# A change to a kernel

A Trainium2 kernel in raw Bass. Each change is traced through the code before it is run; then its result is given, and at the end why.

## The inputs

From the reference program:

~~~python
D_MODEL = 2048
BATCH = 1
SEQ = 512
DEPTH = 1
DEC_BATCH = 8
DEC_SEQ = 16
PAST_LEN = 256
CHUNK = 64
D_MIX = D_MODEL
D_A = D_MIX // 2
D_B = D_MIX - D_A
A_HEADS = 4
A_DV = D_A // A_HEADS
A_DQK = A_DV // 2
QK_W = 2 * A_HEADS * A_DQK
CONV_W = 4
B_GROUP = 16
B_GROUPS = D_B // B_GROUP
B_STATE = 64
D_FF = -(-8 * D_MODEL // (3 * 256)) * 256
N_IN = QK_W + 2 * D_A + 2 * A_HEADS + D_B
EPS = 1e-6
kernel_name = 'hymba_mlstm_s5_stream_step'
~~~

The reference program's inputs, by name, type and shape:

~~~text
x_prompt: float32 [1, 512, 2048]
x_sample: float32 [8, 16, 2048]
state_conv: float32 [1, 8, 3, 1024]
state_mlstm_c: float32 [1, 8, 4, 256, 128]
state_mlstm_n: float32 [1, 8, 4, 128]
state_mlstm_m: float32 [1, 8, 4]
state_s5_re: float32 [1, 8, 64, 64]
state_s5_im: float32 [1, 8, 64, 64]
g_pre_mix: float32 [1, 2048]
w_in: float32 [1, 2048, 4104]
w_conv: float32 [1, 4, 1024]
b_conv: float32 [1, 1024]
b_igate: float32 [1, 4]
b_fgate: float32 [1, 4]
g_mh: float32 [1, 1024]
s5_lam_re: float32 [1, 64, 64]
s5_lam_im: float32 [1, 64, 64]
s5_log_dt: float32 [1, 64]
s5_b_re: float32 [1, 64, 64, 16]
s5_b_im: float32 [1, 64, 64, 16]
s5_c_re: float32 [1, 64, 16, 64]
s5_c_im: float32 [1, 64, 16, 64]
s5_d: float32 [1, 1024]
w_glu: float32 [1, 1024, 1024]
b_glu: float32 [1, 1024]
w_out: float32 [1, 2048, 2048]
g_post_mix: float32 [1, 2048]
g_pre_ffn: float32 [1, 2048]
w_gate: float32 [1, 2048, 5632]
w_up: float32 [1, 2048, 5632]
w_down: float32 [1, 5632, 2048]
g_post_ffn: float32 [1, 2048]
~~~

## The kernel

This version passes the check below. Parts that the changes do not touch are left out, as marked.

~~~python
from contextlib import ExitStack
import numpy as np
import concourse.bass as bass
from concourse import mybir
from concourse.alu_op_type import AluOpType as ALU
F32 = mybir.dt.float32
F32R = mybir.dt.float32r
ACT = mybir.ActivationFunctionType
AX = mybir.AxisListType
P = 128
D = 2048
KT = D // P
SEQ, NB, DSEQ = 512, 8, 16
TT = (SEQ + NB * DSEQ) // P
T = TT * P
HALF = T // 2
SAMPLE = SEQ // P
H, DV, DQK = 4, 256, 128
VA1 = DV + 1
QK = 2 * H * DQK
DA = H * DV
DB = D - DA
CONV = 4
HIST = CONV - 1
G, GI, NS = 64, 16, 64
PAIRS = G // 2
FR = P // GI
STEPS = T // FR
PSTEPS = SEQ // FR
BP = 4
BLOCKS = PAIRS // BP
DFF = 5632
FB = 512
NFB = DFF // FB
EPS = 1e-6
UNIT = 2048
U_S5, U_QK, U_V, U_OG = 0, 8, 16, 24
U_GLU, U_OUT, U_FFN = 32, 36, 52
N_UNITS = U_FFN + 12 * NFB
COL_V, COL_OG, COL_GATE, COL_U = QK, QK + DA, QK + 2 * DA, QK + 2 * DA + 2 * H
MASKED = -1.0e30
ROUND = 12582912.0
TWO_PI = 2.0 * np.pi
# ... lines 44 to 46 left out
KB = 1024
GP = 12
GW = GP * (KT - 1) + P
R_CONV, R_BCONV, R_BGLU, R_GMH, R_S5D, R_HIST = 0, 4, 5, 6, 7, 8
NROWS = R_HIST + NB * HIST
def build(nc, a, o):
    base = nc.sbuf_base + (-nc.sbuf_base) % 32
    CONST, RING, R1, R2 = 0, 7 * KB, 55 * KB, 135 * KB
    def at(name, shape, offset, dtype=F32):
        return nc.alloc_sbuf_tensor_at(name, shape, dtype, offset=base + offset)
    place = [CONST]
    def const(name, shape, dtype=F32):
        t = at(name, shape, place[0], dtype)
        place[0] += -(-int(np.prod(shape[1:])) * 4 // 32) * 32
        assert place[0] <= 7 * KB, place[0]
        return t
# ... lines 63 to 66 left out
    conv_tail = const("conv_tail", [P, 8, 27])
    diag16 = const("diag16", [P, GI])
    n0 = const("n0", [P, NB, H])
    n_new = const("n_new", [P, NB, H])
    exp_neg_m = const("exp_neg_m", [P, TT, H])
    stat = const("stat", [P, 8, 20])
    bgate = const("bgate", [36, 1])
    m0s = const("m0s", [4, NB])
    decay = const("decay", [P, H, NB])
    vec = const("vec", [P, NROWS])
    raw = [at(f"raw{s}", [P, UNIT], RING + 8 * KB * s) for s in range(2)]
    w_hi = [at(f"w_hi{s}", [P, UNIT], RING + 16 * KB + 8 * KB * s, F32R) for s in range(2)]
    w_lo = [at(f"w_lo{s}", [P, UNIT], RING + 32 * KB + 8 * KB * s, F32R) for s in range(2)]
# ... lines 80 to 113 left out
    Q = R1 + 42 * KB + 256
# ... lines 115 to 126 left out
    s5_io = at("s5_io", [P, 2, 2, P], RING + 46 * KB)
# ... lines 128 to 155 left out
    mix = at("mix", [P, TT, D], R2)
    g_post = at("g_post", [P, D], R2 + 40 * KB)
    g_ffn = at("g_ffn", [P, D], R2 + 48 * KB)
    xres = [at(f"xres{s}", [P, D], place) for s, place in
            enumerate((R2 + 56 * KB, R2 + 64 * KB, RING + 32 * KB, RING + 40 * KB))]
# ... lines 161 to 169 left out
    def dram(name, shape):
        return nc.dram_tensor(name, shape, F32, kind="Internal").ap()
# ... lines 172 to 179 left out
    with ExitStack() as ctx:
        psum = ctx.enter_context(nc.psum_tensor("psum", [P, 8, 512], F32))
        def sem(name):
            return ctx.enter_context(nc.semaphore(name))
        raw_loaded = [sem(f"raw_loaded{s}") for s in range(2)]
        hi_ready, lo_ready = sem("hi_ready"), sem("lo_ready")
        pe_done = sem("pe_done")
# ... lines 187 to 189 left out
        ssq_ready, mean_ready, root_ready = sem("ssq_ready"), sem("mean_ready"), sem("root_ready")
# ... lines 191 to 200 left out
        tok_evac = sem("tok_evac")
# ... lines 202 to 207 left out
        u_loaded, s5_in = [sem(f"u_loaded{s}") for s in range(2)], sem("s5_in")
# ... lines 209 to 239 left out
        ha_stored, hrow_loaded = ([sem(f"ha_stored{s}") for s in range(2)],
                                  [sem(f"hrow_loaded{s}") for s in range(2)])
        oat_done, oat_hi, oat_lo = sem("oat_done"), sem("oat_hi"), sem("oat_lo")
        gate_ready, ob_first, ob_ready, ob_hi, ob_lo = (
            sem("gate_ready"), sem("ob_first"), sem("ob_ready"), sem("ob_hi"), sem("ob_lo"))
        gp_loaded, xr_loaded = sem("gp_loaded"), [sem(f"xr_loaded{s}") for s in range(4)]
        mix_normed, xr_ready, xr_stored = (
            sem("mix_normed"), sem("xr_ready"), [sem(f"xr_stored{s}") for s in range(4)])
        acc_zero, sg_ready, hid_ready, h_hi_ready, h_lo_ready = (
            sem("acc_zero"), sem("sg_ready"), sem("hid_ready"), sem("h_hi_ready"), sem("h_lo_ready"))
        last_loaded, ff_normed = sem("last_loaded"), sem("ff_normed")
        y_by_pool, y_by_dve = sem("y_by_pool"), sem("y_by_dve")
        res_stored = sem("res_stored")
        def step_slices(tile):
            if tile < SAMPLE:
                return a["x_prompt"][0, P * tile:P * (tile + 1), :]
            return a["x_sample"].rearrange("b t d -> (b t) d")
        w_in, w_glu, w_out = a["w_in"][0], a["w_glu"][0], a["w_out"][0]
        w_gate, w_up, w_down = a["w_gate"][0], a["w_up"][0], a["w_down"][0]
        def cols_of(w, col, width=P):
            return w[:, bass.ds(col, width)].rearrange("(k p) n -> p k n", p=P)
        def rows_of(w, row, col):
            return w[bass.ds(row, 4 * P), bass.ds(col, 512)].rearrange("(k p) n -> p k n", p=P)
        def as_unit(t, k):
            return t[:].rearrange("p (k n) -> p k n", k=k)
        def streams(t):
            return t[:, HIST + SEQ:].rearrange("p (b s) -> p b s", b=NB)
        def powers(eng, after, dst, tmp, first, matrix, pairs, sign):
            n = pairs.stop - pairs.start
            shape = [P, n, FR, GI]
            lr, li = (lbp[:, r, pairs, first:first + FR].unsqueeze(3).to_broadcast(shape) for r in range(2))
            xr, xi = (matrix[:, r, pairs, :].unsqueeze(2).to_broadcast(shape) for r in range(2))
            re, im = (dst[:, r, :, :].rearrange("p q (k i) -> p q k i", k=FR) for r in range(2))
            t = tmp[:].rearrange("p q (k i) -> p q k i", k=FR)
            add, sub = (ALU.add, ALU.subtract) if sign > 0 else (ALU.subtract, ALU.add)
            eng.tensor_tensor(re, lr, xr, ALU.mult)
            after(eng.tensor_tensor(t, li, xi, ALU.mult))
            after(eng.tensor_tensor(re, re, t, add))
            eng.tensor_tensor(im, lr, xi, ALU.mult)
            after(eng.tensor_tensor(t, li, xr, ALU.mult))
            return eng.tensor_tensor(im, im, t, sub)
        def input_powers(eng, after, k):
            return powers(eng, after, bpw[k % 2], btmp[k % 2], 0, bbar, slice(BP * k, BP * (k + 1)), -1)
        PIPE = [(stage, k - lag) for k in range(TT + 2) for stage, lag in (("sums", 0), ("split", 1))
                if 0 <= k - lag < TT]
        PIPE2 = [(stage, k - lag) for k in range(TT + 2)
                 for stage, lag in (("mix", 0), ("hidden", 1), ("split", 2)) if 0 <= k - lag < TT]
        s5_c = {0: a["s5_c_re"], 1: a["s5_c_im"]}
        s5_b = {0: a["s5_b_re"], 1: a["s5_b_im"]}
        s5_state = {0: a["state_s5_re"], 1: a["state_s5_im"]}
        ON_POOL, ON_DVE = (0, 2), (1, 3, 4)
        N_SMALL = 18
        block = ctx.enter_context(nc.Block())
        OUT_SMALL = 9
        def store_y(sp, t):
            dst = (o["y_prompt"][0, P * t:P * (t + 1), :] if t < SAMPLE else
                   o["y_sample"].rearrange("b t d -> (b t) d"))
            if t in ON_POOL:
                sp.wait_ge(y_by_pool, ON_POOL.index(t) + 1)
            else:
                sp.wait_ge(y_by_dve, ON_DVE.index(t) + 1)
            sp.dma_start(dst, xlast[t][:]).then_inc(res_stored, 16)
        @block.sync
        def _(sp):
            def load(n, s, src, k):
                sp.wait_ge(lo_ready, n - 1)
                sp.dma_start(as_unit(raw[s], k), src).then_inc(raw_loaded[s], 16)
            for t in (1, 3):
                sp.dma_start(xrow[t][:], step_slices(t)).then_inc(x_loaded[t], 16)
            for s in range(2):
                sp.dma_start(as_unit(raw[s], KT), cols_of(w_in, COL_U + P * s)).then_inc(raw_loaded[s], 16)
            with sp.Fori(1, 4) as i:
                for j in range(2):
# ... lines 313 to 322 left out
                for j in range(4):
                    load(4 * i + (U_V + j), j % 2, rows_of(w_in, 4 * P * j, 512 * i + COL_V), 4)
            def load_cpw(k):
                sp.dma_start(cpw[k % 2][:], cpw_dram[k]).then_inc(cpw_loaded[k % 2], 16)
            sp.wait_ge(cpw_stored, 16 * 2 * BLOCKS)
            sp.wait_ge(pe_done, 5 * U_GLU)
            load_cpw(0)
            for h in range(2):
                for r in range(FR):
                    sp.dma_start(u_in[GI * (7 - r):GI * (8 - r), G // 2 * h:G // 2 * (h + 1), :],
                                 u_dram[DB // 2 * h:DB // 2 * (h + 1), STEPS * r:STEPS * (r + 1)]
                                 .rearrange("(g i) c -> i g c", i=GI)).then_inc(u_loaded[h], 16)
            load_cpw(1)
            for r in range(2):
                sp.dma_start(s5_io[:, r, :, :],
                             s5_state[r][0].rearrange("b (a g) p -> (b a) (g p)", g=2)
                             .rearrange("(q x) p -> x q p", q=2)).then_inc(s5_in, 16)
            for k in range(BLOCKS):
                if k + 2 < BLOCKS:
                    sp.wait_ge(k_done, k + 1)
                    load_cpw(k + 2)
                sp.wait_ge(k_ready, 2 * k + 2)
                sp.dma_start(k_dram[k], kpad[k % 2][:]).then_inc(k_stored[k % 2], 16)
            def head_state(x, h, v):
                return x[0, :, h].rearrange("b (v p) d -> v p b d", v=2)[v]
            def load_c0(h):
                for v in range(2):
                    sp.dma_start(c0n[h % 2][:, v, :, :], head_state(a["state_mlstm_c"], h, v)
                                 ).then_inc(c0_loaded[h % 2], 16)
            def load_toep(k):
                sp.wait_ge(k_stored[k % 2], 16 * (k // 2 + 1))
                for r in range(FR):
                    sp.dma_start(toep[k % 4][GI * r:GI * (r + 1), :, :],
                                 k_dram[k].rearrange("(g j) c -> j g c", j=GI)[:, :, GI * r:GI * r + P]
                                 ).then_inc(toep_loaded[k % 4], 16)
            def load_og(t):
                sp.dma_start(og_in[t % 2][:].rearrange("p h v -> p (h v)"), og_dram[P * t:P * (t + 1), :]
                             ).then_inc(og_loaded[t % 2], 16)
# ... lines 361 to 388 left out
            def load_hrow(t):
                sp.dma_start(hrow[t % 2][:], ha_dram[P * t:P * (t + 1), :]).then_inc(hrow_loaded[t % 2], 16)
            def load_z(k):
                sp.wait_ge(y_stored[k % 2], 16 * FR * (k // 2 + 1))
                if k >= 2:
                    sp.wait_ge(z_loaded[k % 2], 16 * (k // 2))
                sp.dma_start(z[:, k, :], y_dram[P * k:P * (k + 1), :]).then_inc(z_loaded[k % 2], 16)
# ... lines 396 to 419 left out
            for t in range(4):
                if t + 2 < TT and t < 2:
                    sp.wait_ge(oat_done, 2 * t + 2)
                    load_hrow(t + 2)
                if t == 1:
                    sp.wait_ge(oat_done, 6)
                    load_hrow(4)
                if t < 2:
                    load(U_GLU + 2 + t, t % 2, cols_of(w_glu, 256 * (t + 2), 256), 8)
                else:
                    load(U_OUT + t - 2, t % 2, rows_of(w_out, 4 * P * (t - 2), 0), 4)
            for j in range(2, 4):
                load(U_OUT + j, j % 2, rows_of(w_out, 4 * P * j, 0), 4)
            with sp.Fori(1, 4) as i:
                for j in range(4):
                    load(4 * i + (U_OUT + j), j % 2, rows_of(w_out, 4 * P * j, 512 * i), 4)
            for s in range(2):
                sp.dma_start((g_post, g_ffn)[s][:], a[("g_post_mix", "g_pre_ffn")[s]].broadcast_to((P, D))
                             ).then_inc(gp_loaded, 16)
            for t in range(TT):
                if t == 2:
                    load(U_FFN, 0, cols_of(w_gate, 0), KT)
                    load(U_FFN + 1, 1, cols_of(w_up, 0), KT)
                if t == 2:
                    sp.wait_ge(pe_done, 5 * U_FFN)
                if t < 4:
                    sp.dma_start(xres[t][:], step_slices(t)).then_inc(xr_loaded[t], 16)
            for t in range(TT):
                sp.wait_ge(xr_ready, t + 1)
                sp.dma_start(x_dram[P * t:P * (t + 1), :], xres[t % 4][:]).then_inc(xr_stored[t % 4], 16)
                if t == 0:
                    sp.wait_ge(normed, TT + 1)
                    sp.wait_ge(xr_stored[0], 16)
                    sp.dma_start(xres[0][:], step_slices(4)).then_inc(xr_loaded[0], 16)
            for j in range(2, 8):
                load(U_FFN + j, j % 2, cols_of((w_gate, w_up)[j % 2], P * (j // 2)), KT)
            for j in range(4):
                load(U_FFN + 8 + j, j % 2, rows_of(w_down, 0, 512 * j), 4)
            with sp.Fori(1, NFB) as i:
# ... lines 459 to 461 left out
                for j in range(4):
                    load(12 * i + (U_FFN + 8 + j), j % 2, rows_of(w_down, FB * i, 512 * j), 4)
            sp.wait_ge(pe_done, 5 * (N_UNITS - 4))
            sp.dma_start(g_last[:], a["g_post_ffn"].broadcast_to((P, D))).then_inc(gp_loaded, 16)
            for s in range(4):
                sp.wait_ge(xr_stored[s], 32 if s == 0 else 16)
# ... lines 468 to 473 left out
        def _(pe):
            PARTS = ((0, 0), (0, 1), (1, 0))
            def transpose_rows(src, first):
                for q in range(4):
                    n = first + q
                    if n >= 4:
                        pe.wait_ge(tr_lo, n - 3)
                    for k in range(4):
                        m = pe.transpose(psum[:, q, P * k:P * (k + 1)],
                                         src[:, P * (4 * q + k):P * (4 * q + k + 1)], ident[:])
                    m.then_inc(tr_done, 1)
            def channel_unit(slot, bank, rows, kts=KT, part=0, rows_ready=None):
                w = (w_hi[slot], w_lo[slot])
                width = UNIT // kts
# ... lines 488 to 498 left out
                return m
            def row_unit(slot, rows, k0, first, last):
                w = (w_hi[slot], w_lo[slot])
                for t in range(TT):
                    for k in range(4):
                        for wp, rp in PARTS:
                            m = pe.matmul(psum[:, t, :], rows[rp][:, k0 + k, P * t:P * (t + 1)],
                                          w[wp][:, 512 * k:512 * (k + 1)],
                                          start=(first and k == 0 and wp == 0 and rp == 0),
                                          stop=(last and k == 3 and wp == 1))
                    m.then_inc(pe_done, 1)
            xt = (xt_hi, xt_lo)
            pe.wait_ge(const_ready, 3)
# ... lines 512 to 528 left out
            for j in range(2):
                pe.wait_ge(lo_ready, j + 1)
                channel_unit(j, 2 * j, xt).then_inc(pe_done, 5)
            with pe.Fori(1, 4) as i:
                for j in range(2):
                    pe.wait_ge(lo_ready, 2 * i + (j + 1))
                    pe.wait_ge(bank_free, 2 * i + (j - 1))
                    channel_unit(j, 2 * j, xt).then_inc(pe_done, 5)
            pe.wait_ge(gate_w_ready, 2)
            pe.wait_ge(small_ev, 2)
# ... lines 539 to 551 left out
            with pe.Fori(0, 4) as i:
                for j in range(2):
                    pe.wait_ge(lo_ready, 2 * i + (U_QK + j + 1))
                    pe.wait_ge(bank_free, 2 * i + (U_QK + j - 1))
                    channel_unit(j, 2 * j, xt).then_inc(pe_done, 5)
            pe.wait_ge(bank_free, 16)
            for j in range(4):
                pe.wait_ge(lo_ready, U_V + j + 1)
                row_unit(j % 2, xt, 4 * j, j == 0, j == 3)
            with pe.Fori(1, 4) as i:
                pe.wait_ge(tok_evac, 5 * i)
                for j in range(4):
                    pe.wait_ge(lo_ready, 4 * i + (U_V + j + 1))
# ... lines 565 to 569 left out
            m.then_inc(tail_done, 1)
            pe.wait_ge(s5_in, 32)
            for r in range(2):
                for q in range(2):
# ... lines 574 to 576 left out
            pe.wait_ge(tail_ev, 1)
            pe.wait_ge(tok_evac, 20)
            pe.wait_ge(s5_state_in, 2)
            def transpose_input(k):
                pe.wait_ge(bpw_ready[k % 2], k // 2 + 1)
                if k:
                    pe.wait_ge(bwt_ready, k)
                for r in range(2):
                    for q in range(BP):
                        m = pe.transpose(psum[:, 6 + r, P * q:P * (q + 1)], bpw[k % 2][:, r, q, :], ident[:])
                m.then_inc(bwt_done, 1)
# ... lines 588 to 736 left out
            def mlstm_to_channels(t):
                pe.wait_ge(hrow_loaded[t % 2], 16 * (t // 2 + 1))
                for q in range(2):
                    n = 2 * t + q
                    if n >= 4:
                        pe.wait_ge(oat_lo, n - 3)
                    for k in range(4):
                        m = pe.transpose(psum[:, 4 + n % 4, P * k:P * (k + 1)],
                                         hrow[t % 2][:, P * (4 * q + k):P * (4 * q + k + 1)], ident[:])
                    m.then_inc(oat_done, 1)
# ... lines 747 to 777 left out
            BANKS = [q % 8 if q < 16 else q - 12 for q in range(20)]
# ... lines 779 to 813 left out
        def _(act):
            chained = [0]
            def after(ins):
                chained[0] += 1
                ins.then_inc(act_chain, 1)
                act.wait_ge(act_chain, chained[0])
            def split(half, s):
                act.wait_ge(raw_loaded[s], 16 * half + 16)
                act.wait_ge(pe_done, 10 * half + (5 * s - 5))
                act.activation(w_hi[s][:], raw[s][:], ACT.Copy).then_inc(hi_ready, 1)
# ... lines 824 to 827 left out
            def small(dst, src):
                n_small[0] += 1
                act.dma_start(dst, src).then_inc(small_loaded, 16)
# ... lines 831 to 847 left out
            def rms_sums(n, src, scratch):
                act.activation(scratch, src, ACT.Square, accum_out=stat[:, 0, n:n + 1]).then_inc(ssq_ready, 1)
                act.wait_ge(mean_ready, n + 1)
                act.activation(stat[:, 2, n:n + 1], stat[:, 1, n:n + 1], ACT.Sqrt).then_inc(root_ready, 1)
            def tile_hi(dst, t, first):
                for q in range(4):
                    act.wait_ge(tr_done, first + q + 1)
                    act.activation(dst[:, 4 * q:4 * q + 4, P * t:P * (t + 1)],
                                   psum[:, q, :].rearrange("p (k n) -> p k n", k=4),
                                   ACT.Copy).then_inc(tr_hi, 1)
            for stage, t in PIPE:
# ... lines 859 to 863 left out
                if t == 0:
                    act.dma_start(xrow[0][:], step_slices(4)).then_inc(x_loaded[0], 16)
                if t in (2, 3):
                    act.wait_ge(raw_loaded[t - 2], 16)
# ... lines 868 to 885 left out
            with act.Fori(0, 4) as i:
                for j in range(2):
                    act.wait_ge(pe_done, 10 * i + (5 * j + 5))
                    act.wait_ge(u_stored[j], 16 * i + 16)
                    act.activation(u_out[j][:, :, 0:40],
# ... lines 891 to 912 left out
            with act.Fori(0, 4) as i:
                for j in range(2):
                    act.wait_ge(pe_done, 10 * i + (5 * (U_QK + j) + 5))
                    act.wait_ge(conv_read, 2 * i + (j + 1))
                    buf = conv_in[j]
# ... lines 918 to 929 left out
            with act.Fori(0, 2) as i:
                for j in range(4):
                    if j == 3:
                        for t in range(TT):
                            act.wait_ge(pe_done, 20 * i + (5 * (U_V + 3) + t + 1))
                            act.activation(va[:, t, bass.ds(2 * i, 2), 0:DV],
                                           psum[:, t, :].rearrange("p (h v) -> p h v", h=2),
                                           ACT.Copy).then_inc(tok_evac, 1)
                    split(2 * i + (U_V // 2 + 1 + j // 2), j % 2)
            for c in range(2):
                for j in range(4):
                    if j == 3:
                        for t in range(TT):
                            n = TT * c + t
                            act.wait_ge(pe_done, 5 * (U_OG + 4 * c + 3) + t + 1)
                            if n >= 2:
                                act.wait_ge(og_stored[n % 2], 16 * (n // 2))
                            act.activation(og_out[n % 2][:], psum[:, t, :], ACT.Sigmoid).then_inc(tok_evac, 1)
                            act.wait_ge(tok_evac, 10 + n + 1)
                            act.dma_start(og_dram[P * t:P * (t + 1), 512 * c:512 * (c + 1)],
                                          og_out[n % 2][:]).then_inc(og_stored[n % 2], 16)
# ... lines 951 to 991 left out
            def head_sums(t):
                act.wait_ge(num_evac, H * (t + 1))
                for h in range(H):
                    m = act.activation(sq_out[:], hraw[t % 2][:, h, 0:DV], ACT.Square,
                                       accum_out=stat[:, 4, 4 * t + h:4 * t + h + 1])
                    if h < H - 1:
                        after(m)
                m.then_inc(oa_sums, 1)
                act.wait_ge(oa_mean, t + 1)
                act.activation(stat[:, 6, 4 * t:4 * t + 4], stat[:, 5, 4 * t:4 * t + 4],
                               ACT.Sqrt).then_inc(oa_root, 1)
            def store_ha(t):
                act.wait_ge(oa_ready, t + 1)
                act.dma_start(ha_dram[P * t:P * (t + 1), :], og_in[t % 2][:].rearrange("p h v -> p (h v)")
                              ).then_inc(ha_stored[t % 2], 16)
# ... lines 1007 to 1052 left out
            for r in range(2):
                act.dma_start(o[("s5re_p", "s5im_p")[r]][0, 0].rearrange("(a g) p -> a (g p)", g=2),
                              s5p_out[:, r, :]).then_inc(out_stored, 16)
                act.dma_start(o[("s5re_s", "s5im_s")[r]][0].rearrange("b (a g) p -> (b a) (g p)", g=2)
                              .rearrange("(q x) p -> x q p", q=2), s5_io[:, r, :, :]).then_inc(out_stored, 16)
            def z_part(c):
                if 0 <= c < BLOCKS:
                    act.wait_ge(z_loaded[c % 2], 16 * (c // 2 + 1))
                    act.activation(z[:, c, :], z[:, c, :], ACT.Gelu_apprx_tanh).then_inc(z_ready, 1)
                if c >= 1:
                    act.wait_ge(z_ready, c)
                    act.activation(z_hi[:, c - 1, :], z[:, c - 1, :], ACT.Copy).then_inc(z_hi_ready, 1)
# ... lines 1065 to 1078 left out
            def mlstm_tile(t):
                for q in range(2):
                    n = 2 * t + q
                    act.wait_ge(oat_done, n + 1)
                    for k in range(4):
                        m = act.activation(ot_hi[:, 4 * q + k, P * t:P * (t + 1)],
                                           psum[:, 4 + n % 4, P * k:P * (k + 1)], ACT.Copy,
                                           scale=chan[:, 4 * q + k, R_GMH:R_GMH + 1])
                    m.then_inc(oat_hi, 1)
            mlstm_tile(0)
            mlstm_tile(1)
            for j in range(4):
                for c in range(2):
                    n = 2 * j + c
                    act.wait_ge(pe_done, 5 * (U_GLU + j) + 2 + 3 * c)
                    act.activation(psum[:, 2 * c:2 * c + 2, 0:HALF], psum[:, 2 * c:2 * c + 2, 0:HALF],
                                   ACT.Sigmoid, bias=chan[:, n, R_BGLU:R_BGLU + 1]).then_inc(gate_ready, 1)
                    act.wait_ge(ob_ready, n + 1)
                    act.activation(ot_hi[:, 8 + n, :], ob[:], ACT.Copy).then_inc(ob_hi, 1)
                split((U_GLU + 2 + j) // 2, j % 2)
                if j + 2 < TT:
                    mlstm_tile(j + 2)
            def out_chunk(i, last=False):
                for j in range(4):
                    if j == 3:
                        for t in range(TT):
                            act.wait_ge(pe_done, 20 * i + (5 * (U_OUT + 3) + t + 1))
                            act.activation(mix[:, t, bass.ds(512 * i, 512)], psum[:, t, :],
                                           ACT.Copy).then_inc(tok_evac, 1)
                    if not (last and j >= 2):
                        split(2 * i + (U_OUT // 2 + 1 + j // 2), j % 2)
            with act.Fori(0, 3) as i:
                out_chunk(i)
            out_chunk(3, last=True)
            act.wait_ge(tok_evac, 40)
            n = TT
            for stage, t in PIPE2:
                if stage == "mix":
                    rms_sums(n, mix[:, t, :], psum[:, 4:8, :])
                elif stage == "hidden":
                    act.wait_ge(xr_ready, t + 1)
                    rms_sums(n, xres[t % 4][:], psum[:, 4:8, :])
                else:
                    tile_hi(ht_hi, t, 4 * TT + 4 * t)
                    if t >= 3:
                        split(U_FFN // 2, t - 3)
                n += stage != "split"
            for s in range(2):
                act.wait_ge(xr_stored[s], 16 * (2 - s))
            def ffn_block(i, last=False):
                for j in range(12):
                    p = j // 2
                    bank = 4 * (p % 2)
                    if j < 8 and j % 2 == 0:
                        act.wait_ge(pe_done, 60 * i + (5 * (U_FFN + j) + 5))
                        if p:
                            act.wait_ge(hid_ready, 8 * i + 2 * p)
                        for h in range(2):
                            act.activation(sg[:, h, :], psum[:, bank + h, 0:HALF], ACT.Silu).then_inc(sg_ready, 1)
                    elif j < 8:
                        for h in range(2):
                            act.wait_ge(hid_ready, 8 * i + (2 * p + h + 1))
                            if p == 0 and h == 0:
                                act.wait_ge(pe_done, 60 * i + 5 * U_FFN)
                            act.activation(h_hi[:, p, HALF * h:HALF * (h + 1)], hid[:, h, :],
                                           ACT.Copy).then_inc(h_hi_ready, 1)
                    if not (last and j >= 10):
                        split(6 * i + ((U_FFN + 2 + j) // 2), j % 2)
# ... lines 1147 to 1149 left out
            for t in range(TT):
                act.wait_ge(tok_evac, 40 + 20 * NFB - TT + t + 1)
                rms_sums(3 * TT + t, acc[:, t, :], psum[:, 0:4, :])
        @block.vector
        def _(dve):
            chained = [0]
            def after(ins):
                chained[0] += 1
                ins.then_inc(dve_chain, 1)
                dve.wait_ge(dve_chain, chained[0])
            def split(n, s):
                dve.wait_ge(hi_ready, n + 1)
                dve.tensor_tensor(w_lo[s][:], raw[s][:], w_hi[s][:].bitcast(F32),
                                  ALU.subtract).then_inc(lo_ready, 1)
            def rms_factor(n):
                dve.wait_ge(ssq_ready, n + 1)
                dve.tensor_scalar(stat[:, 1, n:n + 1], stat[:, 0, n:n + 1], 1.0 / D, EPS, ALU.mult,
                                  ALU.add).then_inc(mean_ready, 1)
                dve.wait_ge(root_ready, n + 1)
                after(dve.reciprocal(stat[:, 3, n:n + 1], stat[:, 2, n:n + 1]))
                return stat[:, 3, n:n + 1]
            def tile_lo(hi, lo, t, first):
                for q in range(4):
                    dve.wait_ge(tr_hi, first + q + 1)
                    cols = (slice(None), slice(4 * q, 4 * q + 4), slice(P * t, P * (t + 1)))
                    dve.tensor_tensor(lo[cols], psum[:, q, :].rearrange("p (k n) -> p k n", k=4),
                                      hi[cols].bitcast(F32), ALU.subtract).then_inc(tr_lo, 1)
            for stage, t in PIPE:
                if stage == "sums":
                    f = rms_factor(t)
                    if t == 0:
                        dve.wait_ge(g_loaded, 16)
                    dve.scalar_tensor_tensor(out=xrow[t % 4][:], in0=xrow[t % 4][:], scalar=f, in1=gbc[:],
                                             op0=ALU.mult, op1=ALU.mult).then_inc(normed, 1)
                    continue
                tile_lo(xt_hi, xt_lo, t, 4 * t)
# ... lines 1186 to 1200 left out
            def v(n):
                return dis[:, n, :]
            def tt(out, x, y, op):
                after(dve.tensor_tensor(v(out), v(x), v(y), op))
# ... lines 1205 to 1243 left out
            STEPS_CONV = 9
# ... lines 1245 to 1327 left out
            for j in range(3):
                split(U_OG + 5 + j, (5 + j) % 2)
            dve.wait_ge(pe_done, 5 * U_GLU)
            dve.memset(bdiag[0][:], 0.0)
            after(dve.memset(bdiag[1][:], 0.0))
            def block_diagonal(k):
                if k >= 2:
                    dve.wait_ge(k_done, k - 1)
                for g in range(2):
                    dve.tensor_copy(bdiag[k % 2][64 * g:64 * g + 64, :, :, GI * g:GI * (g + 1)],
                                    bbar[64 * g:64 * g + 64, :, BP * k:BP * (k + 1), :]).then_inc(bdiag_ready, 1)
# ... lines 1339 to 1365 left out
            def head_norm(t):
# ... lines 1367 to 1375 left out
                after(dve.tensor_tensor(mean, mean, f, ALU.mult))
                dve.tensor_scalar(mean, mean, 1.0 / DV, EPS, ALU.mult, ALU.add).then_inc(oa_mean, 1)
                dve.wait_ge(oa_root, t + 1)
                after(dve.reciprocal(stat[:, 6, 4 * t:4 * t + 4], stat[:, 6, 4 * t:4 * t + 4]))
# ... lines 1380 to 1441 left out
            def z_lo_part(c):
                dve.wait_ge(z_hi_ready, c + 1)
                dve.tensor_tensor(z_lo[:, c, :], z[:, c, :], z_hi[:, c, :].bitcast(F32),
                                  ALU.subtract).then_inc(z_lo_ready, 1)
# ... lines 1446 to 1450 left out
            def mlstm_tile(t):
                for q in range(2):
                    n = 2 * t + q
                    dve.wait_ge(oat_hi, n + 1)
                    for k in range(4):
                        kt = 4 * q + k
                        m = dve.scalar_tensor_tensor(
                            out=ot_lo[:, kt, P * t:P * (t + 1)], in0=psum[:, 4 + n % 4, P * k:P * (k + 1)],
                            scalar=chan[:, kt, R_GMH:R_GMH + 1],
                            in1=ot_hi[:, kt, P * t:P * (t + 1)].bitcast(F32), op0=ALU.mult, op1=ALU.subtract)
                    m.then_inc(oat_lo, 1)
            mlstm_tile(0)
            mlstm_tile(1)
            for j in range(4):
                for c in range(2):
                    n = 2 * j + c
                    dve.wait_ge(gate_ready, n + 1)
                    if n:
                        dve.wait_ge(ob_lo, n)
                    for h in range(2):
                        fr = slice(4 * h, 4 * h + 4)
# ... lines 1472 to 1478 left out
                    dve.tensor_tensor(ot_lo[:, 8 + n, :], ob[:], ot_hi[:, 8 + n, :].bitcast(F32),
                                      ALU.subtract).then_inc(ob_lo, 1)
                split(U_GLU + 2 + j, j % 2)
                if j + 2 < TT:
                    mlstm_tile(j + 2)
            with dve.Fori(0, 3) as i:
                for j in range(4):
                    split(4 * i + (U_OUT + 2 + j), j % 2)
            for j in range(2):
                split(U_FFN - 2 + j, j)
            dve.wait_ge(gp_loaded, 32)
            n = TT
            for stage, t in PIPE2:
                if stage == "mix":
                    f = rms_factor(n)
                    dve.scalar_tensor_tensor(out=mix[:, t, :], in0=mix[:, t, :], scalar=f, in1=g_post[:],
                                             op0=ALU.mult, op1=ALU.mult).then_inc(mix_normed, 1)
                elif stage == "hidden":
                    f = rms_factor(n)
                    dve.scalar_tensor_tensor(out=mix[:, t, :], in0=xres[t % 4][:], scalar=f, in1=g_ffn[:],
                                             op0=ALU.mult, op1=ALU.mult).then_inc(normed, 1)
                else:
                    tile_lo(ht_hi, ht_lo, t, 4 * TT + 4 * t)
                    if t >= 3:
                        dve.wait_ge(xr_stored[t - 1], 16)
                        split(U_FFN + t - 3, t - 3)
                n += stage != "split"
            def ffn_block(i, last=False):
                for j in range(12):
                    p = j // 2
                    bank = 4 * (p % 2)
                    if j < 8 and j % 2:
                        dve.wait_ge(pe_done, 60 * i + (5 * (U_FFN + j) + 5))
                        for h in range(2):
                            dve.wait_ge(sg_ready, 8 * i + (2 * p + h + 1))
                            if p:
                                dve.wait_ge(h_lo_ready, 8 * i + 2 * p)
                            dve.tensor_tensor(hid[:, h, :], sg[:, h, :], psum[:, bank + 2 + h, 0:HALF],
                                              ALU.mult).then_inc(hid_ready, 1)
                        for h in range(2):
                            dve.wait_ge(h_hi_ready, 8 * i + (2 * p + h + 1))
                            cols = (slice(None), p, slice(HALF * h, HALF * (h + 1)))
                            dve.tensor_tensor(h_lo[cols], hid[:, h, :], h_hi[cols].bitcast(F32),
                                              ALU.subtract).then_inc(h_lo_ready, 1)
                    if j >= 8:
                        for t in range(TT):
                            q = TT * (j - 8) + t
                            if last and j == 11 and t >= 2:
                                finish(t - 2)
                            dve.wait_ge(pe_done, 60 * i + (5 * (U_FFN + j) + t + 1))
                            if q == 0:
                                dve.wait_ge(tok_evac, 20 * i + 40)
                            bank = q % 8 if q < 16 else q - 12
                            cols = slice(512 * (j - 8), 512 * (j - 7))
                            dve.tensor_tensor(acc[:, t, cols], acc[:, t, cols], psum[:, bank, :],
                                              ALU.add).then_inc(tok_evac, 1)
                    if not (last and j >= 10):
                        split(12 * i + (U_FFN + 2 + j), j % 2)
            def finish(t):
                f = rms_factor(3 * TT + t)
                if t == 0:
                    dve.wait_ge(gp_loaded, 48)
                m = dve.scalar_tensor_tensor(out=acc[:, t, :], in0=acc[:, t, :], scalar=f, in1=g_last[:],
                                             op0=ALU.mult, op1=ALU.mult)
                if t in ON_POOL:
                    m.then_inc(ff_normed, 1)
                    return
                after(m)
                dve.wait_ge(last_loaded, 16 * TT)
                dve.tensor_tensor(xlast[t][:], xlast[t][:], acc[:, t, :], ALU.add).then_inc(y_by_dve, 1)
# ... lines 1549 to 1555 left out
        def _(pool):
            chained = [0]
            def after(ins):
                chained[0] += 1
                ins.then_inc(pool_chain, 1)
                pool.wait_ge(pool_chain, chained[0])
# ... lines 1562 to 1573 left out
            def cmul(dst, x, y, tmp):
                pool.tensor_tensor(dst[0], x[0], y[0], ALU.mult)
                after(pool.tensor_tensor(tmp, x[1], y[1], ALU.mult))
                after(pool.tensor_tensor(dst[0], dst[0], tmp, ALU.subtract))
                pool.tensor_tensor(dst[1], x[0], y[1], ALU.mult)
                after(pool.tensor_tensor(tmp, x[1], y[0], ALU.mult))
                after(pool.tensor_tensor(dst[1], dst[1], tmp, ALU.add))
# ... lines 1581 to 1593 left out
            for n in range(2 * BLOCKS):
# ... lines 1595 to 1599 left out
                pool.dma_start(cpw_dram[n // 2][:, :, 2 * (n % 2):2 * (n % 2) + 2, :], cpw_out[:]
                               ).then_inc(cpw_stored, 16)
            pool.wait_ge(pe_done, 5 * U_GLU)
            after(pool.memset(sel[:], 0.0))
            pool.affine_select(out=sel[:], in_=sel[:], compare_op=ALU.not_equal, fill=1.0, base=0,
# ... lines 1605 to 1612 left out
            def advance(dst, state, tmp, done):
                shape = list(state.shape)
                lam = [lam8[:, r, :, :] if len(shape) == 3 else
                       lam8[:, r, :, :].unsqueeze(3).to_broadcast(shape) for r in range(2)]
                pool.tensor_tensor(tmp[0], lam[0], state, ALU.mult).then_inc(scan_step, 1)
                pool.tensor_tensor(tmp[1], lam[1], state[:, ::-1], ALU.mult).then_inc(scan_step, 1)
                pool.wait_ge(scan_step, done + 1)
                pool.tensor_tensor(dst, dst, tmp[0], ALU.add).then_inc(scan_step, 1)
                pool.wait_ge(scan_step, done + 3)
                pool.tensor_tensor(dst, dst, tmp[1], ALU.add).then_inc(scan_step, 1)
                pool.wait_ge(scan_step, done + 4)
# ... lines 1624 to 1631 left out
            for t in range(TT):
                pool.wait_ge(mix_normed, t + 1)
                pool.wait_ge(xr_loaded[t % 4], 16 * (t // 4 + 1))
                pool.tensor_tensor(xres[t % 4][:], xres[t % 4][:], mix[:, t, :], ALU.add).then_inc(xr_ready, 1)
            pool.wait_ge(tr_done, 8 * TT)
            pool.memset(acc[:].rearrange("p t d -> p (t d)"), 0.0).then_inc(acc_zero, 1)
# ... lines 1638 to 1641 left out
_INS = ["x_prompt", "x_sample", "state_conv", "state_mlstm_c", "state_mlstm_n", "state_mlstm_m",
# ... lines 1643 to 1646 left out
_OUTS = {"y_prompt": (1, SEQ, D), "y_sample": (NB, DSEQ, D),
# ... lines 1648 to 1651 left out
def kernel(**inputs):
# ... lines 1653 to 1656 left out
    for name in _INS:
        x = np.ascontiguousarray(inputs[name])
        arrays[f"in_{name}"] = x
        ins[name] = nc.dram_tensor(f"in_{name}", x.shape, mybir.dt.from_np(x.dtype), kind="ExternalInput").ap()
    for name, shape in _OUTS.items():
        outs[name] = nc.dram_tensor(f"out_{name}", shape, F32, kind="ExternalOutput").ap()
# ... lines 1663 to 1666 left out
~~~

## The check

Each version is built for the chip and then run in the instruction-level simulator with its race detector on. The run must end, and the outputs must be finite and agree with the reference within bounds. A version can fail by a data race, a semaphore race, a deadlock, NaN or inf, wrong values, a read of memory that it has not written, or a refusal by the build. The simulator fills memory that was never written with NaN and refuses most reads of bytes that still belong to an earlier tile.

## Change 1, to the kernel above

~~~diff
--- before.py
+++ after.py
@@ -70,6 +70,7 @@
     n_new = const("n_new", [P, NB, H])
     exp_neg_m = const("exp_neg_m", [P, TT, H])
     stat = const("stat", [P, 8, 20])
+    mix_sq = const("mix_sq", [P, 4, TT])
     bgate = const("bgate", [36, 1])
     m0s = const("m0s", [4, NB])
     decay = const("decay", [P, H, NB])
@@ -243,6 +244,7 @@
         gate_ready, ob_first, ob_ready, ob_hi, ob_lo = (
             sem("gate_ready"), sem("ob_first"), sem("ob_ready"), sem("ob_hi"), sem("ob_lo"))
         gp_loaded, xr_loaded = sem("gp_loaded"), [sem(f"xr_loaded{s}") for s in range(4)]
+        mix_copied = sem("mix_copied")
         mix_normed, xr_ready, xr_stored = (
             sem("mix_normed"), sem("xr_ready"), [sem(f"xr_stored{s}") for s in range(4)])
         acc_zero, sg_ready, hid_ready, h_hi_ready, h_lo_ready = (
@@ -282,8 +284,8 @@
             return powers(eng, after, bpw[k % 2], btmp[k % 2], 0, bbar, slice(BP * k, BP * (k + 1)), -1)
         PIPE = [(stage, k - lag) for k in range(TT + 2) for stage, lag in (("sums", 0), ("split", 1))
                 if 0 <= k - lag < TT]
-        PIPE2 = [(stage, k - lag) for k in range(TT + 2)
-                 for stage, lag in (("mix", 0), ("hidden", 1), ("split", 2)) if 0 <= k - lag < TT]
+        PIPE2 = [(stage, k - lag) for k in range(TT + 1)
+                 for stage, lag in (("hidden", 0), ("split", 1)) if 0 <= k - lag < TT]
         s5_c = {0: a["s5_c_re"], 1: a["s5_c_im"]}
         s5_b = {0: a["s5_b_re"], 1: a["s5_b_im"]}
         s5_state = {0: a["state_s5_re"], 1: a["state_s5_im"]}
@@ -326,6 +328,10 @@
                 sp.dma_start(cpw[k % 2][:], cpw_dram[k]).then_inc(cpw_loaded[k % 2], 16)
             sp.wait_ge(cpw_stored, 16 * 2 * BLOCKS)
             sp.wait_ge(pe_done, 5 * U_GLU)
+            for r in range(2):
+                sp.dma_start(s5_io[:, r, :, :],
+                             s5_state[r][0].rearrange("b (a g) p -> (b a) (g p)", g=2)
+                             .rearrange("(q x) p -> x q p", q=2)).then_inc(s5_in, 16)
             load_cpw(0)
             for h in range(2):
                 for r in range(FR):
@@ -333,10 +339,6 @@
                                  u_dram[DB // 2 * h:DB // 2 * (h + 1), STEPS * r:STEPS * (r + 1)]
                                  .rearrange("(g i) c -> i g c", i=GI)).then_inc(u_loaded[h], 16)
             load_cpw(1)
-            for r in range(2):
-                sp.dma_start(s5_io[:, r, :, :],
-                             s5_state[r][0].rearrange("b (a g) p -> (b a) (g p)", g=2)
-                             .rearrange("(q x) p -> x q p", q=2)).then_inc(s5_in, 16)
             for k in range(BLOCKS):
                 if k + 2 < BLOCKS:
                     sp.wait_ge(k_done, k + 1)
@@ -430,20 +432,21 @@
                     load(U_OUT + t - 2, t % 2, rows_of(w_out, 4 * P * (t - 2), 0), 4)
             for j in range(2, 4):
                 load(U_OUT + j, j % 2, rows_of(w_out, 4 * P * j, 0), 4)
+            sp.wait_ge(ob_lo, 8)
+            sp.wait_ge(oat_done, 2 * TT)
+            for s in range(2):
+                sp.dma_start((g_post, g_ffn)[s][:], a[("g_post_mix", "g_pre_ffn")[s]].broadcast_to((P, D))
+                             ).then_inc(gp_loaded, 16)
+            for t in range(2):
+                sp.dma_start(xres[t][:], step_slices(t)).then_inc(xr_loaded[t], 16)
             with sp.Fori(1, 4) as i:
                 for j in range(4):
                     load(4 * i + (U_OUT + j), j % 2, rows_of(w_out, 4 * P * j, 512 * i), 4)
-            for s in range(2):
-                sp.dma_start((g_post, g_ffn)[s][:], a[("g_post_mix", "g_pre_ffn")[s]].broadcast_to((P, D))
-                             ).then_inc(gp_loaded, 16)
-            for t in range(TT):
-                if t == 2:
-                    load(U_FFN, 0, cols_of(w_gate, 0), KT)
-                    load(U_FFN + 1, 1, cols_of(w_up, 0), KT)
-                if t == 2:
-                    sp.wait_ge(pe_done, 5 * U_FFN)
-                if t < 4:
-                    sp.dma_start(xres[t][:], step_slices(t)).then_inc(xr_loaded[t], 16)
+            load(U_FFN, 0, cols_of(w_gate, 0), KT)
+            load(U_FFN + 1, 1, cols_of(w_up, 0), KT)
+            sp.wait_ge(pe_done, 5 * U_FFN)
+            for t in range(2, 4):
+                sp.dma_start(xres[t][:], step_slices(t)).then_inc(xr_loaded[t], 16)
             for t in range(TT):
                 sp.wait_ge(xr_ready, t + 1)
                 sp.dma_start(x_dram[P * t:P * (t + 1), :], xres[t % 4][:]).then_inc(xr_stored[t % 4], 16)
@@ -1098,31 +1101,37 @@
                 split((U_GLU + 2 + j) // 2, j % 2)
                 if j + 2 < TT:
                     mlstm_tile(j + 2)
+            def mix_root(t):
+                act.wait_ge(mean_ready, TT + t + 1)
+                act.activation(stat[:, 2, TT + t:TT + t + 1], stat[:, 1, TT + t:TT + t + 1],
+                               ACT.Sqrt).then_inc(root_ready, 1)
             def out_chunk(i, last=False):
                 for j in range(4):
                     if j == 3:
                         for t in range(TT):
                             act.wait_ge(pe_done, 20 * i + (5 * (U_OUT + 3) + t + 1))
                             act.activation(mix[:, t, bass.ds(512 * i, 512)], psum[:, t, :],
-                                           ACT.Copy).then_inc(tok_evac, 1)
+                                           ACT.Copy).then_inc(mix_copied, 1)
+                            act.wait_ge(mix_copied, 5 * i + (t + 1))
+                            act.activation(psum[:, t, :], psum[:, t, :], ACT.Square,
+                                           accum_out=mix_sq[:, bass.ds(i, 1), t]).then_inc(tok_evac, 1)
+                            if last and t:
+                                mix_root(t - 1)
                     if not (last and j >= 2):
                         split(2 * i + (U_OUT // 2 + 1 + j // 2), j % 2)
             with act.Fori(0, 3) as i:
                 out_chunk(i)
             out_chunk(3, last=True)
             act.wait_ge(tok_evac, 40)
-            n = TT
+            mix_root(TT - 1)
             for stage, t in PIPE2:
-                if stage == "mix":
-                    rms_sums(n, mix[:, t, :], psum[:, 4:8, :])
-                elif stage == "hidden":
+                if stage == "hidden":
                     act.wait_ge(xr_ready, t + 1)
-                    rms_sums(n, xres[t % 4][:], psum[:, 4:8, :])
+                    rms_sums(2 * TT + t, xres[t % 4][:], psum[:, 4:8, :])
                 else:
                     tile_hi(ht_hi, t, 4 * TT + 4 * t)
                     if t >= 3:
                         split(U_FFN // 2, t - 3)
-                n += stage != "split"
             for s in range(2):
                 act.wait_ge(xr_stored[s], 16 * (2 - s))
             def ffn_block(i, last=False):
@@ -1161,8 +1170,8 @@
                 dve.wait_ge(hi_ready, n + 1)
                 dve.tensor_tensor(w_lo[s][:], raw[s][:], w_hi[s][:].bitcast(F32),
                                   ALU.subtract).then_inc(lo_ready, 1)
-            def rms_factor(n):
-                dve.wait_ge(ssq_ready, n + 1)
+            def rms_factor(n, sums):
+                dve.wait_ge(ssq_ready, sums + 1)
                 dve.tensor_scalar(stat[:, 1, n:n + 1], stat[:, 0, n:n + 1], 1.0 / D, EPS, ALU.mult,
                                   ALU.add).then_inc(mean_ready, 1)
                 dve.wait_ge(root_ready, n + 1)
@@ -1176,7 +1185,7 @@
                                       hi[cols].bitcast(F32), ALU.subtract).then_inc(tr_lo, 1)
             for stage, t in PIPE:
                 if stage == "sums":
-                    f = rms_factor(t)
+                    f = rms_factor(t, t)
                     if t == 0:
                         dve.wait_ge(g_loaded, 16)
                     dve.scalar_tensor_tensor(out=xrow[t % 4][:], in0=xrow[t % 4][:], scalar=f, in1=gbc[:],
@@ -1487,12 +1496,19 @@
             for j in range(2):
                 split(U_FFN - 2 + j, j)
             dve.wait_ge(gp_loaded, 32)
-            n = TT
+            for t in range(TT):
+                n = TT + t
+                dve.wait_ge(tok_evac, 35 + t + 1)
+                after(dve.tensor_reduce(stat[:, 0, n:n + 1], mix_sq[:, :, t], AX.X, ALU.add))
+                dve.tensor_scalar(stat[:, 1, n:n + 1], stat[:, 0, n:n + 1], 1.0 / D, EPS, ALU.mult,
+                                  ALU.add).then_inc(mean_ready, 1)
+                dve.wait_ge(root_ready, n + 1)
+                after(dve.reciprocal(stat[:, 3, n:n + 1], stat[:, 2, n:n + 1]))
+                dve.scalar_tensor_tensor(out=mix[:, t, :], in0=mix[:, t, :], scalar=stat[:, 3, n:n + 1],
+                                         in1=g_post[:], op0=ALU.mult, op1=ALU.mult).then_inc(mix_normed, 1)
             for stage, t in PIPE2:
-                if stage == "mix":
-                    f = rms_factor(n)
-                    dve.scalar_tensor_tensor(out=mix[:, t, :], in0=mix[:, t, :], scalar=f, in1=g_post[:],
-                                             op0=ALU.mult, op1=ALU.mult).then_inc(mix_normed, 1)
+                if stage == "hidden":
+                    f = rms_factor(2 * TT + t, TT + t)
                 elif stage == "hidden":
                     f = rms_factor(n)
                     dve.scalar_tensor_tensor(out=mix[:, t, :], in0=xres[t % 4][:], scalar=f, in1=g_ffn[:],
@@ -1502,7 +1518,6 @@
                     if t >= 3:
                         dve.wait_ge(xr_stored[t - 1], 16)
                         split(U_FFN + t - 3, t - 3)
-                n += stage != "split"
             def ffn_block(i, last=False):
                 for j in range(12):
                     p = j // 2
@@ -1535,7 +1550,7 @@
                     if not (last and j >= 10):
                         split(12 * i + (U_FFN + 2 + j), j % 2)
             def finish(t):
-                f = rms_factor(3 * TT + t)
+                f = rms_factor(3 * TT + t, 2 * TT + t)
                 if t == 0:
                     dve.wait_ge(gp_loaded, 48)
                 m = dve.scalar_tensor_tensor(out=acc[:, t, :], in0=acc[:, t, :], scalar=f, in1=g_last[:],
~~~

### Trace

1. The hunks in order.
 - Consts: `mix_sq` [P,4,5] is added, 80 bytes padded to 96 per partition.
 - Semaphores: `mix_copied` is new.
 - `PIPE2` loses the "mix" stage: hidden has lag 0, split has lag 1, over TT+1 trips.
 - SP: the two `s5_io` loads move ahead of `load_cpw(0)`.
 - SP: the `g_post`/`g_ffn` loads and `xres[0..1]` move ahead of the output-weight Fori, behind `ob_lo` 8 and `oat_done` 10. `xres[2..3]` stay behind `pe_done` 5*U_FFN.
 - ACT: `mix_root`; the evacuation becomes Copy and then an in-place Square with `accum_out` into `mix_sq`. The mix sums pass disappears.
 - DVE: `rms_factor(n, sums)`; a mix loop of its own; the "hidden" branch of the PIPE2 loop is edited.
 - DVE: `finish` passes `2 * TT + t`.

2. Space and names. `mix_sq` is allocated in `build` before its use by ACT (writer) and DVE (reader). The printed consts from `conv_tail` to `vec` sum to 864+64+128+128+96+640+96+32+32+128+128 = 2336 bytes with the new one. Lines 63 to 66 hold more consts, so the total against 7168 cannot be formed. The growth is 96 bytes.

3. Does the moved `s5_io` load overwrite live weights? It lies at RING+46 KiB to RING+48 KiB, the tail of `w_lo[1]` (RING+40 to 48 KiB). It stays behind `sp.wait_ge(pe_done, 5 * U_GLU)`, which is 160, so units 0 to 31 have been consumed. PE reads it after `pe.wait_ge(s5_in, 32)`, and two loads give 32. Only its place among the DMA issues changed, and the full count of 32 still covers both transfers.

4. The early `g_post`, `g_ffn`, `xres[0]`, `xres[1]` loads fill R2+40 to R2+72 KiB. The old tenants of these bytes are in left-out lines. `ob_lo` reaches 8 only after the last `ob` split, which follows `gate_ready` 8 and therefore `pe_done` of the last GLU unit. `oat_done` reaches 10 after all ten `hrow` transposes. Those cover the GLU inputs and `hrow`; any other tenant is unseen and is not guessed at. Can these waits stall SP? SP has already issued U_OUT 0 to 3, and DVE's GLU loop needs units up to U_GLU+5, which is U_OUT+1. `mlstm_tile(4)` needs `load_hrow(4)`, issued at t == 1. Both counts can be reached.

5. Output evacuation, PSUM side. For i = 0, t = 0: PE finishes bank 0, ACT copies to `mix[:, 0, 0:512]` and raises `mix_copied` to 1, waits for `5*0+1`, then squares bank 0 in place and raises `tok_evac` to 21. For i = 2, t = 3 the wait is 14, which is the 14th copy. For i = 3, t = 4 the wait is 20. One increment of `tok_evac` per tile per chunk is kept, 20 in total on top of 20, so PE's reuse of the bank stays behind the Square. ScalarE may read and write PSUM, and the write is fp32. `mix_sq[:, bass.ds(i, 1), t]` is a [P,1] output at column 5*i+t; i = 0..3 and t = 0..4 cover all 20 columns.

6. Does the new root handshake lock up? In chunk 3 ACT raises `tok_evac` to 36 at t = 0 and 37 at t = 1, then waits in `mix_root(0)` for `mean_ready` 6. DVE must reach its mix loop: it needs the two last splits, and ACT issues both before j == 3 in `out_chunk(3, last=True)`; it also needs `gp_loaded` 32, from the earlier loads. It then waits for `tok_evac` 36, reduces four columns, chains, and raises `mean_ready` to 6. ACT raises `root_ready` to 6 and DVE passes. The last is `mix_root(4)`: `mean_ready` 10 after `tok_evac` 40. This closes, and the `tensor_reduce` result is read after an `after` wait, so the same-engine read is covered as the Trainium skill's "VectorE: DVE Perf Modes" requires.

7. Counts in the statistics. `ssq_ready` is raised 5 times in PIPE, 0 times for mix, then at 6..10 for hidden; `rms_factor(2*TT+t, TT+t)` waits for 6+t. `mean_ready` for hidden tile 0 becomes 11, and ACT's `rms_sums(10, ...)` waits for 11. `finish` waits for `ssq_ready` 11+t. The numbering is consistent.

8. What does the DVE hidden branch now issue? The code after the change reads:
 `if stage == "hidden": f = rms_factor(2 * TT + t, TT + t)`
 `elif stage == "hidden": f = rms_factor(n)` followed by `dve.scalar_tensor_tensor(out=mix[:, t, :], in0=xres[t % 4][:], ..., in1=g_ffn[:] ...).then_inc(normed, 1)`.
 The second test repeats the first, so its body can never run. `n` and the one-argument call are never evaluated, so Python raises nothing. The first branch only computes `f`. The multiplication by `g_ffn` into `mix` and its `normed` increment are therefore missing for all five tiles.

9. Who needs that increment? The printed increments of `normed` are the one in PIPE, executed for t = 0..4, giving 5, and the dead one. SP, in the x_dram loop at t == 0, executes `sp.wait_ge(normed, TT + 1)`, which is 6. Before the change hidden tile 0 supplied the sixth. Now the value stays at 5.

10. Following the run. Pool adds mix into `xres[0]` after `mix_normed` 1 and `xr_loaded[0]` 16, so `xr_ready` is 1. SP passes `xr_ready` 1, stores `xres[0]`, and stops at `normed` >= 6. Behind it sit the reload of `xres[0]` with tile 4, all remaining x_dram stores, and the loads from U_FFN+2 on. Pool at t = 4 waits for `xr_loaded[0]` 32, which only that reload gives. ACT waits for `xr_ready` 5 in hidden stage 4, if it gets so far. No engine can raise `normed` any more.

11. Could something fail earlier? DVE at split 0 waits for `tr_hi`, ACT for `tr_done`; the PE lines that transpose `mix` are left out, so whether they wait on `normed` is not visible. If they did not, un-normalised values would be transposed, but the SP stop remains and no output y is completed. The `xres[2..3]` loads stay behind `pe_done` 260, past which `w_lo` has no reader until U_FFN+1's split, which waits for `xr_stored[t - 1]`. That wait is kept: at t = 3 for slot 2 and at t = 4 for slot 3. The removed mix stage carried `rms_sums` scratch in banks 4 to 7; the hidden stage still starts after `tok_evac` 40.

12. Weighing. The missing `normed` increment is certain on every schedule and stops SP at value 5 against 6. A conflict with an unseen tenant of R2+40 to R2+72 KiB is merely possible. The forecast is a hang in the pre-FFN normalisation phase, with SP waiting for ever.

Verdict before the run: it deadlocks (chance of passing: 2 in 100).

### Result

The version deadlocked.

~~~text
DeadlockException: Deadlock detected!
simulate(): machine quiescent with 25 timeline(s) still parked — deadlock:
  core 0 I-4123: parked on SemWait { wait: SyncWait { sync_type: semaphore, id: 115, ant_name: Some("normed"), wait_mode: sem_ge_imm, wait_value: Some(6), wait_reg: None }, receive_overhead_ns: 12 }
  core 0 I-6363: parked on SemWait { wait: SyncWait { sync_type: semaphore, id: 116, ant_name: Some("tr_done"), wait_mode: sem_ge_imm, wait_value: Some(21), wait_reg: None }, receive_overhead_ns: 8 }
  core 0 I-642: parked on SemWait { wait: SyncWait { sync_type: semaphore, id: 115, ant_name: Some("normed"), wait_mode: sem_ge_imm, wait_value: Some(6), wait_reg: None }, receive_overhead_ns: 0 }
[cut]
~~~

## Trying a fix

Steps 8 to 10 found this fault. Both parked waits for `normed` 6 match the missing sixth increment; one is the SP wait of step 9, the other likely PE's. `tr_done` 21 is ACT's `tile_hi` for hidden tile 0, whose first count is 4*5+0+1. The message is cut.

~~~diff
--- before.py
+++ after.py
@@ -1510,6 +1510,4 @@
                 if stage == "hidden":
                     f = rms_factor(2 * TT + t, TT + t)
-                elif stage == "hidden":
-                    f = rms_factor(n)
                     dve.scalar_tensor_tensor(out=mix[:, t, :], in0=xres[t % 4][:], scalar=f, in1=g_ffn[:],
                                              op0=ALU.mult, op1=ALU.mult).then_inc(normed, 1)
~~~

The multiplication by `g_ffn` joins the live branch, so hidden tiles 0 to 4 raise `normed` to 6 through 10 and `mix` gets its normalised values. SP can then reload `xres[0]`, and Pool can reach `xr_ready` 5. `mean_ready` and `root_ready` still advance by five per pass. The fix takes no space. What remains is a race that the deadlock hid. Chance of passing: 82 in 100.

The patched version passed the check.

The patched version passed, so the increments of `normed` now reach 6 and the run ends with right values; it was not run on a chip. The patch cures the fault and gives up no part of the change. The try's "likely PE's" is a guess at left-out lines. The try speaks of a race that the deadlock hid. The passing run, which holds both the early loads and the moved `s5_io` loads, showed none. The printed lines show no other place to mend.

## Why change 1 failed

The deciding rule comes from the code: a wait needs a value that issued increments can reach, and in an `if`/`elif` chain a repeated test issues nothing. Before the change a single "hidden" branch held both the factor and the multiplication with its increment. A chip would hang too, as the Trainium skill's "Debugging Trainium Hangs" lists unsatisfiable semaphore waits as a cause; not run.

The trace in hindsight. The forecast was right, by the real cause. Steps 8 and 9 decided it.

Step 11 is false in "`w_lo` has no reader until U_FFN+1's split". A split writes `w_lo`, and the first is that of U_FFN at t = 3 into `w_lo[0]`; U_FFN+1 follows at t = 4. Step 4 is loose in "all ten `hrow` transposes": `mlstm_to_channels` issues ten groups of four, and `oat_done` counts the groups. The value 10 is still the last.

Step 11 left open whether the transposes wait on `normed`. The second parked wait for 6 makes that likely. Step 4 rested on left-out tenants of R2+40 to R2+72 KiB; the patched version keeps those early loads and passes, so the simulator found no conflict there. Step 2 left the constant total open, and the patched version builds with `mix_sq`.

To carry over. When a branch chain is edited, as when a software-pipeline stage is removed, read the resulting `if`/`elif` tests for a repeated condition, and count the increments in the live branches against each wait on that semaphore.
